# A change to a kernel

A Trainium2 kernel in Tile. Each change is traced through the code before it is run; then its result is given, and at the end why.

## The inputs

From the reference program:

~~~python
D_MODEL = 1024
BATCH = 1
SEQ = 512
DEPTH = 1
HEAD_DIM = 64
MIX_WIDTH = D_MODEL
N_HEADS_A = (MIX_WIDTH // 2) // HEAD_DIM
N_HEADS_B = (MIX_WIDTH // 2) // HEAD_DIM
D_NOPE = HEAD_DIM
D_ROPE = HEAD_DIM // 2
KV_RANK = 2 * HEAD_DIM
V_DIM = HEAD_DIM
IDX_HEADS = 8
IDX_DIM = HEAD_DIM
TOPK_MAX = 256
Q_BLOCK = 128
DILATED_PATTERNS = ((128, 1), (512, 4), (2048, 16))
CROSS_HEADS = 4
CROSS_HEAD_DIM = D_MODEL // CROSS_HEADS
MEM_TOKENS = 256
D_FF = 4 * D_MODEL
ROPE_THETA = 10000.0
NORM_EPS = 1e-6
IN_SIZES = (N_HEADS_A * D_NOPE,
            N_HEADS_A * D_ROPE,
            KV_RANK,
            D_ROPE,
            IDX_HEADS * IDX_DIM,
            IDX_DIM,
            IDX_HEADS,
            3 * N_HEADS_B * HEAD_DIM)
IN_COLS = 512 + 256 + 128 + 32 + 512 + 64 + 8 + 1536 if D_MODEL == 1024 else int(np.sum(IN_SIZES))
DEPTH_2 = 2
GRID_W = 64
CTX_LEN = 256
MIX_WIDTH_2 = D_MODEL
S5_WIDTH = (3 * MIX_WIDTH_2) // 4
S5_H = 16
S5_P = 64
CONV_K = 3
def setup_inputs(seed=0):
    out = dict(first_inputs(seed))
    for name, value in second_inputs(seed + 1).items():
        if name != "x":
            out[name + "_2"] = value
    return out
def setup_inputs(seed=0):
    import zlib
    import numpy as np
    out = dict(_drawn_inputs(seed))
    spreads = {}
    factors = {'norm_mix_g': 3.369,
     'kv_norm_g': 8.0,
     'norm_cross_g': 8.0,
     'norm_mem_g': 8.0,
     'norm_mlp_g': 3.66,
     'norm_final_g': 3.396,
     'ctx_2': 64.0,
     'c_ctx_2': 64.0,
     'norm_g_2': 8.0,
     'ada_b_2': 3.788,
     's5_lam_re_2': 64.0,
     's5_lam_im_2': 38.976,
     's5_log_step_2': 55.712,
     's5_b_re_2': 48.64,
     's5_b_im_2': 45.264,
     's5_c_re_2': 51.76,
     's5_c_im_2': 54.728,
     's5_d_2': 7.582,
     's5_glu_w_2': 2.945,
     's5_glu_b_2': 42.579,
     'pool_scale_2': 40.98,
     'final_g_2': 7.983}
    for name, (base, spread) in spreads.items():
        noise = np.random.default_rng([zlib.crc32(name.encode()), seed]).standard_normal(out[name].shape)
        drawn = base * np.exp(spread * noise) if base else spread * noise
        out[name] = __import__('jax').numpy.asarray(drawn.astype(out[name].dtype))
    for name, factor in factors.items():
        out[name] = (out[name] * factor).astype(out[name].dtype)
    return out
~~~

## The kernel

This version passes the check below. Parts that the changes do not touch are left out, as marked.

~~~python
import math
from itertools import chain
import numpy as np
import concourse.bass as bass
import concourse.tile as tile
from concourse import bacc, mybir
from concourse._compat import with_exitstack
from concourse.bass_utils import run_bass_kernel_spmd
from concourse.masks import make_identity
F32 = mybir.dt.float32
F32R = mybir.dt.float32r
AF = mybir.ActivationFunctionType
OP = mybir.AluOpType
AX = mybir.AxisListType
PSUM = bass.MemoryType.PSUM
S = 512
D = 1024
NB = S // 128
NEG = -1e30
TAKEN = -3e38
def shape_constants():
    f = np.float32
    c = {}
    def rope_tables(d):
        inv = np.power(f(10000.0), -np.arange(0, d, 2, dtype=f) / f(d)).astype(f)
        ang = (np.arange(S, dtype=f)[:, None] * inv[None, :]).astype(f)
        cos, sin = np.cos(ang), np.sin(ang)
        return np.concatenate([cos, cos], 1), np.concatenate([-sin, sin], 1)
# ... lines 29 to 67 left out
class Net:
    def __init__(self, ctx, tc, A, dbg=None):
        self.ctx, self.tc, self.nc, self.A = ctx, tc, tc.nc, A
        self._dbg = dbg or {}
        self.n = 0
    def dbg(self, name, ap):
        if name in self._dbg:
            self.nc.gpsimd.dma_start(self._dbg[name], ap)
    def nm(self, s):
        self.n += 1
        return f"{s}_{self.n}"
    def setup(self):
        ctx, tc, nc, A = self.ctx, self.tc, self.nc, self.A
        P = lambda name, bufs, **k: ctx.enter_context(tc.tile_pool(name=name, bufs=bufs, **k))
        self.const = P("const", 1)
        self.sm = P("sm", 8)
        self.wp = P("wp", 2)
        self.t4 = P("t4", 12)
        self.big = P("big", 9)
        self.ps = P("ps", 1, space=PSUM)
        self.dram = P("dram", 1, space=bass.MemoryType.DRAM)
        self.ident = self.const.tile([128, 128], F32, name="ident")
        make_identity(nc, self.ident)
        self.mhalf = self.const.tile([128, 1], F32, name="mhalf")
        nc.vector.memset(self.mhalf, -0.5)
        self.sides = []
        self.late = []
    def t4k(self, name):
        return self.t4.tile([128, D], F32, tag="t4", name=self.nm(name))
    def b8(self, name, shape, dtype=F32, pool=None):
        return (pool or self.big).tile(list(shape), dtype, tag="b8", name=self.nm(name))
    def wload(self, src, nk, cols, pool=False, tile=None):
        nc = self.nc
        if not isinstance(cols[0], tuple):
            cols = [cols]
        n = sum(b - a for a, b in cols)
        raw = self.wp.tile([128, nk, n], F32, tag="raw", name=self.nm("raw"))
        o = 0
        for a, b in cols:
            nc.sync.dma_start(raw[:, :, o:o + b - a], src[:, a:b].rearrange("(k p) n -> p k n", p=128))
            o += b - a
        tile = tile or (lambda what, *a: self.wp.tile(*a, tag=what, name=self.nm(what)))
        hi = tile("whi", [128, nk, n], F32R)
        nc.scalar.activation(hi, raw, AF.Copy)
        lo = tile("wlo", [128, nk, n], F32R)
        for k in range(0, nk, 2) if pool else ():
            nc.gpsimd.tensor_sub(lo[:, k:k + 2], raw[:, k:k + 2], hi[:, k:k + 2].bitcast(F32))
        if not pool:
            nc.vector.tensor_sub(lo, raw, hi.bitcast(F32))
        return hi, lo
    def bank(self, tag, bufs):
        return self.ps.tile([128, 512], F32, tag=tag, bufs=bufs, name=self.nm(tag))
    def mm(self):
        return self.bank("mm", 3)
    def trp(self):
        return self.bank("tr", 2)
    def behind(self, n=200):
        return self.tc.high_priority(offset=-n)
    def step(self):
        for side in self.sides:
            next(side, None)
    def after(self, n, f):
        self.late.append((n, f))
    def flush(self, all=False):
        late, self.late = self.late, []
        for n, f in late:
            if n == 1 or all:
                f()
            else:
                self.late.append((n - 1, f))
    def mm3(self, out, ks):
        nc = self.nc
        n = len(ks)
        for i, ((lh, ll), (rh, rl)) in enumerate(ks):
            nc.tensor.matmul(out, lh, rh, start=(i == 0), stop=False)
            nc.tensor.matmul(out, lh, rl, start=False, stop=False)
            nc.tensor.matmul(out, ll, rh, start=False, stop=(i == n - 1))
    def gemm_tok(self, hT, W, cols, evac, blocks=range(NB), pool=99, last=1, then=None, ready=()):
        nk = len(hT)
        nums = list(range(len(cols)))
        groups = [[n] for n in nums[:len(cols) - last]] + [nums[len(cols) - last:]]
        for g in groups:
            ws = [ready[n] if n < len(ready) else self.wload(W, nk, cols[n], n >= pool) for n in g]
            self.step()
            for i in blocks:
                for n, w in zip(g, ws):
                    c = cols[n]
                    self.tok(hT, w, i, c[0] if not isinstance(c[0], tuple) else c[0][0], evac)
                if then and g is groups[-1]:
                    then(i)
        if then:
            self.flush(True)
    def tok(self, hT, w, i, c, evac):
        wh, wl = w
        n = wh.shape[2]
        p = self.mm()[:, :n]
        t = slice(i * 128, i * 128 + 128)
        self.mm3(p, [((h[:, t], l[:, t]), (wh[:, k], wl[:, k])) for k, (h, l) in enumerate(hT)])
        self.flush()
        evac(i, c, n, p)
    def gemm_ch(self, hT, W, cols, evac, pool=99, first=0, ready=()):
        nk = len(hT)
        nt = hT[0][0].shape[1]
        nums = list(range(len(cols)))
        groups = ([(nums[:first], 2)] if first else []) + [([n], 1) for n in nums[first:]]
        for g, parts in groups:
            ws = [ready[n] if n < len(ready) else self.wload(W, nk, cols[n], n >= pool) for n in g]
            self.step()
            for q in range(parts):
                t = slice(q * nt // parts, (q + 1) * nt // parts)
                for n, (wh, wl) in zip(g, ws):
                    for m in range(wh.shape[2] // 128):
                        p = self.mm()[:, :nt // parts]
                        u = slice(m * 128, m * 128 + 128)
                        self.mm3(p, [((wh[:, k, u], wl[:, k, u]), (h[:, t], l[:, t])) for k, (h, l) in enumerate(hT)])
                        self.flush()
                        evac(cols[n][0] + m * 128, t, p)
    def row(self, ap, dst):
        self.nc.gpsimd.dma_start(dst, bass.AP(tensor=ap.tensor, offset=ap.offset, ap=[[0, 128], [1, dst.shape[1]]]))
        return dst
    def rms(self, x, n, junk, eps=1e-6):
        nc = self.nc
        ss = self.sm.tile([128, 1], F32, tag="ss", name=self.nm("ss"))
        nc.scalar.activation(junk, x, AF.Square, scale=1.0 / math.sqrt(n), accum_out=ss)
        r = self.sm.tile([128, 1], F32, tag="rinv", name=self.nm("rinv"))
        nc.gpsimd.tensor_scalar(r, ss, eps, 1.0, op0=OP.add, op1=OP.mult)
        nc.gpsimd.tensor_tensor(r, r, self.mhalf, op=OP.pow)
        return r
    def new_T(self, what, nk=8, nt=S, pool=None):
        per = 2048 // nt
        g = [(self.b8(what + "h", (128, per, nt), F32R, pool), self.b8(what + "l", (128, per, nt), F32R, pool))
             for _ in range(nk // per)]
        return g, [(h[:, k], l[:, k]) for h, l in g for k in range(per)]
    def to_T(self, h, parts, i, perm=False):
        nc = self.nc
        t = slice(i * 128, i * 128 + 128)
        per = parts[0][0].shape[1]
        nk = per * len(parts)
        for k0 in range(0, nk, 4):
            p = self.trp().rearrange("p (k t) -> p k t", t=128)
            for k in range(4):
                nc.tensor.transpose(p[:, k], h[:, (k0 + k) * 128:(k0 + k + 1) * 128], self.ident)
            hi, lo = parts[k0 // per]
            k = k0 % per
            if perm:
                f = lambda a: a[:, k:k + 4].rearrange("p a (k c) -> p a c k", k=8)[:, :, i * 16:i * 16 + 16]
                self.split(p.rearrange("p a (c k) -> p a c k", k=8), f(hi), f(lo))
            else:
                self.split(p, hi[:, k:k + 4, t], lo[:, k:k + 4, t])
    def split(self, src, hi, lo):
        self.nc.scalar.activation(hi, src, AF.Copy)
        self.nc.vector.tensor_sub(lo, src, hi.bitcast(F32))
    def norm_T(self, x, g, hT, i, shift=None, perm=False, wait=0):
        nc = self.nc
        h = self.t4k("h")
        r = self.rms(x, D, h)
        nc.vector.scalar_tensor_tensor(h, x, r, g, op0=OP.mult, op1=OP.mult)
        if shift is not None:
            nc.vector.tensor_add(h, h, shift)
        self.after(wait + 1, lambda: self.to_T(h, hT, i, perm))
        if not wait:
            self.flush()
    def gain_row(self, ap):
        return self.row(ap, self.t4k("gain"))
    def rope(self, src, dst, cos, sin, nh, d):
        nc = self.nc
        hd = d // 2
        n = nh * d
        t = self.t4k("rope")
        a = t[:, :n].rearrange("p (h d) -> p h d", d=d)
        b = t[:, 512:512 + n].rearrange("p (h d) -> p h d", d=d)
        nc.vector.tensor_mul(a, src, cos[:, None, :].to_broadcast([128, nh, d]))
        nc.vector.tensor_mul(b[:, :, :hd], src[:, :, hd:], sin[:, None, :hd].to_broadcast([128, nh, hd]))
        nc.vector.tensor_mul(b[:, :, hd:], src[:, :, :hd], sin[:, None, hd:].to_broadcast([128, nh, hd]))
        nc.vector.tensor_add(dst, a, b)
    def load_x(self):
        nc, A = self.nc, self.A
        x = []
        for i in range(NB):
            t = self.t4k("x")
            nc.sync.dma_start(t, A["x"][0, i * 128:(i + 1) * 128, :])
            x.append(t)
        return x
    def tr(self, srcs, dst, vec=False):
        nc = self.nc
        p = self.trp().rearrange("p (k t) -> p k t", t=128)[:, :len(srcs)]
        m = srcs[0].shape[1]
        for k, s in enumerate(srcs):
            nc.tensor.transpose(p[:m, k], s, self.ident)
        if vec:
            nc.vector.tensor_copy(dst, p[:m])
        else:
            nc.scalar.activation(dst, p[:m], AF.Copy)
    def proj(self):
        nc, A = self.nc, self.A
        W = A["w_in"][0]
        R3 = lambda p, d: p.rearrange("p (h d) -> p h d", d=d)
        ts = [slice(i * 128, i * 128 + 128) for i in range(NB)]
        g = self.gain_row(A["norm_mix_g"][0])
        hp, hT = self.new_T("hT")
        for i, x in enumerate(self.load_x()):
            self.norm_T(x, g, hp, i)
        tab = self.t4k("tab")
        rt = tab[:, :NB * 192].rearrange("p (i n) -> p i n", i=NB)
        nc.gpsimd.dma_start(rt, A["k_rope"].rearrange("(i p) n -> p i n", p=128))
        masks = self.t4k("masks")
        nc.gpsimd.dma_start(masks, A["k_masks"])
        self.dmask, self.cmask = masks[:, :512], masks[:, 512:]
        kvg = self.row(A["kv_norm_g"][0], tab[:, 768:896])
        c64 = [rt[:, i, 0:64] for i in range(NB)]
        s64 = [rt[:, i, 64:128] for i in range(NB)]
        c32 = [rt[:, i, 128:160] for i in range(NB)]
        s32 = [rt[:, i, 160:192] for i in range(NB)]
        kc = self.t4k("kc")
        ckvT, self.kiT = kc[:, :512], kc[:, 512:]
        self.kaT = [self.b8("kaT", (128, 4, 512)) for _ in range(2)]
        self.qaT = [self.b8("qaT", (128, 4, 512)) for _ in range(2)]
        self.kbT = self.b8("kbT", (128, 4, 512), pool=self.big2)
        self.qbT = self.b8("qbT", (128, 4, 512), pool=self.big2)
        self.va = self.b8("va", (128, NB, 512), pool=self.big2)
        self.vb = self.b8("vb", (128, NB, 512), pool=self.big2)
        self.madd = [self.cmask[:, 384:]] + [None] * 3
        iq = [None] + [self.t4k(f"iq{i}") for i in range(1, NB)]
        qiT = [None] + [R3(t[:, :512], 128) for t in iq[1:]]
        self.wi = [None] + [self.sm.tile([128, 8], F32, name=f"wi{i}", bufs=1) for i in range(1, NB)]
# ... lines 293 to 299 left out
        def sbuf(p, n):
            t = self.t4k("pe")
            nc.scalar.activation(t[:, :n], p, AF.Copy)
            return t[:, :n]
        def e_lat(i, c, n, p):
            p = sbuf(p, n)
            t = self.t4k("lat")
# ... lines 307 to 313 left out
            if i:
                nc.gpsimd.tensor_scalar(self.wi[i], p[:, 224:232], 8 ** -0.5 * 64 ** -0.5, 0.0, op0=OP.mult, op1=OP.add)
            def late():
                pp = self.trp()
                nc.tensor.transpose(pp[:, :128], ckv, self.ident)
                nc.tensor.transpose(pp[:32, 128:256], kr, self.ident)
                nc.tensor.transpose(pp[:, 256:384], t[:, 256:384], self.ident)
                nc.scalar.activation(kc.rearrange("p (a t) -> p a t", a=2)[:, :, ts[i]],
                                     pp.rearrange("p (a t) -> p a t", a=2)[:, :, :128], AF.Copy)
                for k in self.kaT:
                    nc.vector.tensor_copy(k[64:96, :, ts[i]], pp[:32, None, 128:256].to_broadcast([32, 4, 128]))
            self.after(1, late)
        def e_idx(i, c, n, p):
            if i == 0:
                return
            p = sbuf(p, n)
            t = self.t4k("qi")[:, :n]
            self.rope(R3(p, 64), R3(t, 64), c64[i], s64[i], 4, 64)
            h = (c - 928) // 128
            self.after(1, lambda: self.tr([t[:, :128], t[:, 128:]], qiT[i][:, h:h + 2]))
        self.gemm_tok(hT, W, [((768, 928), (1440, 1512))], e_lat)
        self.gemm_tok(hT, W, cols(928, 1440, 256), e_idx, blocks=range(1, NB))
        def e_b(dst, base):
            def f(i, c, n, p):
                h0 = (c - base) // 64
                t = self.t4k("qkb")[:, :256]
                self.rope(R3(sbuf(p, n), 64), R3(t, 64), c64[i], s64[i], 4, 64)
                self.step()
                self.after(1, lambda: self.tr([t[:, :128], t[:, 128:]], dst[:, h0 // 2:h0 // 2 + 2, ts[i]], vec=bool(i % 2)))
            return f
        def e_v(i, c, n, p):
            c -= 2536
            nc.scalar.activation(self.vb[:, i, c:c + n], p, AF.Copy)
            self.step()
        self.sides = [chain(*[self.index(i, qiT[i], iq[i][:, 512:]) for i in range(1, NB)])]
        self.gemm_tok(hT, W, cols(2024, 2536, 256), e_b(self.kbT, 2024), pool=0)
        self.gemm_tok(hT, W, cols(1512, 2024, 256), e_b(self.qbT, 1512), pool=0)
        self.gemm_tok(hT, W, cols(2536, 3048, 256), e_v, pool=0)
        self.ob = self.new_T("ob", nk=4)
        for i in range(NB):
            self.attend(i, 0)
        for _ in self.sides[0]:
            pass
        for a in range(4):
            p = self.mm()
            nc.tensor.matmul(p, wukT[:, a], ckvT, start=True, stop=True)
            k = self.kaT[a // 2]
            nc.scalar.activation(k[:64, 2 * (a % 2)], p[:64], AF.Copy)
            nc.vector.tensor_copy(k[:64, 2 * (a % 2) + 1], p[64:])
        for i in range(NB):
            p = self.mm()
            nc.tensor.matmul(p, ckvT[:, ts[i]], wuv.rearrange("p h v -> p (h v)"), start=True, stop=True)
            nc.scalar.activation(self.va[:, i], p, AF.Copy)
        def e_qr(i, c, n, p):
            t = self.t4k("qr")[:, :256]
            self.rope(R3(sbuf(p, n), 32), R3(t, 32), c32[i], s32[i], 8, 32)
            def late():
                pp = self.trp().rearrange("p (k t) -> p k t", t=128)
                for k in range(2):
                    nc.tensor.transpose(pp[:, k], t[:, k * 128:(k + 1) * 128], self.ident)
                for k in range(2):
                    for q in range(4):
                        dst, src = self.qaT[k][64:96, q, ts[i]], pp[q * 32:q * 32 + 32, k]
                        if q % 2:
                            nc.vector.tensor_copy(dst, src)
                        else:
                            nc.scalar.activation(dst, src, AF.Copy)
            self.after(1, late)
        def e_qn(c, t, p):
            q, h = self.qaT[c // 256], c // 64 % 4
            nc.scalar.activation(q[:64, h], p[:64], AF.Copy)
            nc.vector.tensor_copy(q[:64, h + 1], p[64:])
        self.gemm_tok(hT, W, [(512, 768)], e_qr, pool=0)
        self.gemm_ch(hT, W, cols(0, 512, 256), e_qn, pool=0)
        self.oa = self.new_T("oa", nk=4)
        for i in range(NB):
            self.attend(i, 1)
    def index(self, i, qiT, acc):
# ... lines 392 to 394 left out
        for h in range(8):
            p = self.bank("sc", 2)[:, :w]
            u = slice(64 * (h % 2), 64 * (h % 2) + 64)
            nc.tensor.matmul(p, qiT[u, h // 2], self.kiT[u, :w], start=True, stop=True)
            r = self.t4k("relu")[:, :w]
            nc.scalar.activation(r, p, AF.Relu)
# ... lines 401 to 404 left out
        for j in range(16):
            m8 = self.sm.tile([128, 8], F32, tag="m8", name=self.nm("m8"))
# ... lines 407 to 412 left out
    def soft(self, p, mask, scale, w):
        nc = self.nc
        t = self.t4k("soft")
        s, e = t[:, :w], t[:, 512:512 + w]
        st = self.sm.tile([128, 4], F32, tag="st", name=self.nm("st"))
        nc.vector.tensor_tensor_reduce(s, p, mask, scale=-scale, scalar=3e38, op0=OP.add, op1=OP.min,
                                       accum_out=st[:, 0:1])
        nc.scalar.activation(e, s, AF.Exp, bias=st[:, 0:1], scale=-1.0, accum_out=st[:, 1:2])
        nc.vector.reciprocal(st[:, 2:3], st[:, 1:2])
        nc.vector.tensor_scalar(e, e, st[:, 2:3], None, op0=OP.mult)
        return e
# ... lines 424 to 469 left out
    def add_to_x(self, i, c, n, p):
        self.nc.vector.tensor_add(self.x[i][:, c:c + n], p, self.x[i][:, c:c + n])
    def mem_norm(self):
        nc, A = self.nc, self.A
        g = self.gain_row(A["norm_mem_g"][0])
        mp, self.mT = self.new_T("mT", nt=256)
        for i in range(2):
            x = self.t4k("mem")
            nc.sync.dma_start(x, A["mem"][0, i * 128:(i + 1) * 128, :])
            self.norm_T(x, g, mp, i)
    def mem_path(self):
        nc, A = self.nc, self.A
        self.kcT = self.b8("kcT", (128, 8, 256), pool=self.big2)
        self.vc = self.b8("vc", (128, 2, 1024), pool=self.big2)
        W = A["w_kv_cross"][0]
        self.gemm_ch(self.mT, W, cols(0, D, 256), lambda c, t, p: nc.scalar.activation(self.kcT[:, c // 128], p, AF.Copy))
        self.gemm_tok(self.mT, W, cols(D, 2 * D, 256),
                      lambda i, c, n, p: nc.scalar.activation(self.vc[:, i, c - D:c - D + n], p, AF.Copy),
                      blocks=range(2), pool=0)
    def cross(self):
        nc, A = self.nc, self.A
        g = self.gain_row(A["norm_cross_g"][0])
        hp, hT = self.new_T("hc")
# ... lines 493 to 496 left out
        def e_q(c, t, p):
            k = c // 128
            nc.scalar.activation(qT[k // 4][:, k % 4], p, AF.Copy)
# ... lines 500 to 505 left out
        def weights(i, h):
            ts = slice(i * 128, i * 128 + 128)
            p = self.bank("sc", 2)[:, :256]
            for k in range(2):
                nc.tensor.matmul(p, qT[h // 2][:, 2 * (h % 2) + k, ts], self.kcT[:, 2 * h + k], start=(k == 0), stop=(k == 1))
            return self.soft(p, zero, 1.0 / 16, 256)
# ... lines 512 to 543 left out
        nc, A = self.nc, self.A
        hT = self.hm
# ... lines 546 to 554 left out
            def e_up(c, t, p):
                k = c // 128 % 4
                w = t.stop - t.start
                b = self.t4k("r")
                r, s = b[:, :w], b[:, 512:512 + w]
                nc.scalar.activation(r, p, AF.Relu)
                nc.gpsimd.tensor_mul(s, r, r)
                nc.scalar.activation(ap[0][:, k, t], r, AF.Square)
                nc.vector.tensor_sub(ap[1][:, k, t], s, ap[0][:, k, t].bitcast(F32))
# ... lines 564 to 566 left out
        for _ in self.sides.pop():
            pass
        return aT
    def first(self):
        A = self.A
        self.proj()
        self.x = self.load_x()
        self.vectors()
        self.sides = [self.ada()]
        self.gemm_tok(self.ob[1], A["w_out"][0][512:], cols(0, D, 512), self.add_to_x)
        self.mem_norm()
        self.cross()
    def ada(self):
        nc, A = self.nc, self.A
# ... lines 581 to 583 left out
        cond = self.const.tile([128, 2, 8], F32, name="cond")
        ones = self.const.tile([128, 32], F32, name="ones")
# ... lines 586 to 589 left out
        self.adaD = self.dram.tile([2, 6144], F32, name="adaD")
# ... lines 591 to 626 left out
    def ada_rows(self, v, layer):
        o = layer * 3072
        return self.row(self.adaD[v, o + D:o + 2 * D], self.t4k("G")), self.row(self.adaD[v, o:o + D], self.t4k("shift"))
    def chunk_major(self, p, UC, m0, n):
        nc = self.nc
        for m in range(128 // n):
            dst = UC[:n, :, m0 + m]
            src = p[m * n:(m + 1) * n].rearrange("p (g h) -> p g h", h=16)
            if m % 2:
                nc.vector.tensor_copy(dst, src)
            else:
                nc.scalar.activation(dst, src, AF.Copy)
    def ctx_norm(self):
        nc, A = self.nc, self.A
        G, shift = self.ada_rows(1, 0)
        hp, self.cT = self.new_T("cx", nt=256)
        for i in range(2):
            x = self.t4k("ctx")
            nc.sync.dma_start(x, A["ctx_2"][0, i * 128:(i + 1) * 128, :])
            self.norm_T(x, G, hp, i, shift, perm=True)
    def s5_inputs(self, hT, w, u, ctx):
        nc = self.nc
        n, nb = (32, 2) if ctx else (64, NB)
        UC = self.b8("UC", (128, 16, 8, 16))
# ... lines 651 to 664 left out
    def exp(self, x, scr, minus1):
        nc = self.nc
        V = nc.vector
# ... lines 668 to 684 left out
    def s5_load(self):
        nc, A = self.nc, self.A
        self.bb = bb = self.pp.tile([128, 2, 784], F32, tag="bb", bufs=1, name="bb")
        self.cp = cp = self.pp.tile([128, 2, 768], F32, tag="cp", bufs=1, name="cp")
# ... lines 689 to 708 left out
        self.ds = ds = self.pp.tile([64, 24], F32, tag="ds", bufs=1, name="ds")
# ... lines 710 to 715 left out
    def s5_tables(self):
        nc, A = self.nc, self.A
        V = nc.vector
        N = 48
# ... lines 720 to 731 left out
        R = lambda t: t.rearrange("p (g q) -> p g q", g=2)
# ... lines 733 to 769 left out
        pw = self.pp.tile([128, 864], F32, tag="pw", bufs=1, name="pw")[:, :864].rearrange("p (r e n) -> p r e n", r=2, e=9)
        kap = self.pp.tile([128, 2, 48], F32, tag="kap", bufs=1, name="kap")
# ... lines 772 to 786 left out
        self.s5A = self.const.tile([128, 2, 2, 24], F32, name="s5A")
        self.s5B = self.const.tile([128, 2, 2, 24], F32, name="s5B")
# ... lines 789 to 805 left out
    def s5_matrices(self, pw, kap):
        nc, A = self.nc, self.A
        P = nc.gpsimd
        V = nc.vector
        self.WinD = self.dram.tile([128, 24, 2, 2, 128], F32, name="WinD")
        self.ED = self.dram.tile([128, 24, 2, 2, 128], F32, name="ED")
        self.WD = self.dram.tile([48, 16, 240], F32, name="WD")
# ... lines 813 to 826 left out
        z0 = self.pp.tile([64, 24, 16], F32, tag="z0", bufs=1, name="z0")
        ds = self.ds
        for g in range(2):
            u = slice(32 * g, 32 * g + 32)
            V.tensor_mul(z0[u], self.ident[u, None, 32 * g:32 * g + 16].to_broadcast([32, 24, 16]),
                         ds[u, :, None].to_broadcast([32, 24, 16]))
        def cmul(e0, step, b, q, l0, n, minus):
            add, sub = (V.tensor_sub, V.tensor_add) if minus else (V.tensor_add, V.tensor_sub)
            lam, B, dst = [], [], []
# ... lines 836 to 887 left out
    def vectors(self):
        nc, A = self.nc, self.A
        t = self.t4k("vecs")[:32, :128]
        nc.gpsimd.dma_start(t[0:12], A["conv_w_2"][0].rearrange("k (a p) -> (k a) p", p=128))
        nc.gpsimd.dma_start(t[12:16], A["pool_scale_2"].rearrange("o (a p) -> (o a) p", p=128))
        nc.gpsimd.dma_start(t[16:22], A["s5_glu_b_2"].rearrange("o (a p) -> (o a) p", p=128))
        p = self.trp()
        nc.tensor.transpose(p[:, :22], t[:22], self.ident[:22, :22])
        v = self.const.tile([128, 22], F32, name="vecs")
        nc.vector.tensor_copy(v, p[:, :22])
        self.conv_w, self.pool_s, self.glu_b = v[:, 0:12], v[:, 12:16], v[:, 16:22]
    def prep(self):
        with self.tc.tile_pool(name="pp", bufs=7) as self.pp:
            yield from self.s5_load()
            tables = yield from self.s5_tables()
            yield
            yield
            yield from self.s5_matrices(*tables)
    def ptile(self, name):
        return self.pp.tile([128, 576], F32, tag="pp", name=self.nm(name))
    def nat(self, src, hi, lo):
        f = lambda a: a.rearrange("p (c k) -> p k c", k=8)
        return src.rearrange("p (k c) -> p k c", k=8), f(hi), f(lo)
    def gated(self, gate):
        nc = self.nc
        def f(i, c, n, p):
            t = self.t4k("gt")[:, :n]
            nc.vector.tensor_mul(t, p, gate[:, c:c + n])
            nc.vector.tensor_add(self.x[i][:, c:c + n], t, self.x[i][:, c:c + n])
        return f
    def even_in(self, aT, ws):
        nc, A = self.nc, self.A
        V = nc.vector
        W = A["even_w_in_2"][0]
        gf, G, shift = self.rows
        hp, hT = self.new_T("hl")
        def latent(i):
            x = self.x[i]
            self.dbg(f"x3{i}", x)
            r = self.rms(x, D, self.t4k("junk"))
            pos = self.t4k("pos")
            nc.sync.dma_start(pos, A["k_pos"][i * 128:(i + 1) * 128])
            V.scalar_tensor_tensor(x, x, r, gf, op0=OP.mult, op1=OP.mult)
            V.tensor_add(x, x, pos)
            self.dbg(f"xl{i}", x)
            self.norm_T(x, G, hp, i, shift, perm=True, wait=2 + 2)
        self.gemm_tok(aT, A["w_down"][0][7 * 512:], cols(0, D, 512), self.add_to_x, last=2, then=latent)
        U = [self.b8("U", (128, 16, 128)) for _ in range(3)]
        ws = ws + [self.wload(W, 8, (512, 768))]
        for ctx, h in ((True, self.cT), (False, hT)):
            for w, u in zip(ws, U):
                self.s5_inputs(h, w, u, ctx)
        return hT, U
    def even(self, hT, U, vpool):
        nc, A = self.nc, self.A
        V = nc.vector
        W = A["even_w_in_2"][0]
        St = vpool.tile([128, 96, 2, 2, 24], F32, name="St")
        fl = St.rearrange("p s d r g -> p (s d r g)")
        def steps(d, j0, dj, n, g0, gn, swap):
            a = ((95 - j0) * 96 + 48 if d else j0 * 96) + g0
            ap = [list(fl.ap[0]), [-96 * dj if d else 96 * dj, n], [-24 if swap else 24, 2], [1, gn]]
            return bass.AP(tensor=fl.tensor, offset=fl.offset + a + (24 if swap else 0), ap=ap)
        def tree(g0, gn):
            mt = [self.t4k("tree"), self.t4k("tree")]
            for lev in range(5):
                h = 1 << lev
                n = 16 // h
                for d in range(2):
# ... lines 957 to 964 left out
                    V.tensor_mul(m1, a, steps(d, h - 1, 2 * h, n, g0, gn, False))
                    V.tensor_mul(m2, b, steps(d, h - 1, 2 * h, n, g0, gn, True))
                    V.tensor_add(m1, m1, dst)
                    V.tensor_add(dst, m1, m2)
        for gp in range(24):
            o, l = divmod(gp, 8)
            if gp % 2 == 0:
                win = self.t4k("win").rearrange("p (j d r n) -> p j d r n", j=2, d=2, r=2)
                nc.sync.dma_start(win, self.WinD[:, gp:gp + 2])
            p = self.bank("sc", 2)[:, :384].rearrange("p (r n) -> p r n", r=4)
            for d in range(2):
                for r in range(2):
                    for g in range(2):
                        nc.tensor.matmul(p[64 * g:64 * g + 64, 2 * d + r], win[:, gp % 2, d, r, 64 * g:64 * g + 64],
                                         U[o][:, 8 * g + l, 32 * d:32 * d + 96], start=True, stop=True)
            dst = St[:, :, :, :, gp].rearrange("p s d r -> p (d r) s")
            if gp % 2 and gp < 16:
                V.tensor_copy(dst, p)
            else:
# ... lines 984 to 986 left out
        def at(j, swap=False):
            a0, a1 = j * 96, (95 - j) * 96 + 48
            ap = [list(fl.ap[0]), [a1 - a0, 2], [-24, 2] if swap else [24, 2], [1, 24]]
            return bass.AP(tensor=fl.tensor, offset=fl.offset + a0 + (24 if swap else 0), ap=ap)
        m1, m2 = self.t4k("scan")[:, :192].rearrange("p (m d r g) -> m p d r g", m=2, d=2, r=2)
        for j in range(32, 96):
            V.tensor_mul(m1, self.s5A, at(j - 1))
            V.tensor_mul(m2, self.s5B, at(j - 1, swap=True))
            V.tensor_add(m1, m1, at(j))
            V.tensor_add(at(j), m1, m2)
        sz = [self.b8("sz", (128, 4, 512)) for _ in range(2)]
        def e_z(c, ts, p):
            k = (c - D) // 128
            nc.scalar.activation(sz[k // 4][:, k % 4], p, AF.Silu)
        ub = [self.t4.tile([128, NB, 256], F32R, tag="t4", name=self.nm("ub")) for _ in range(2)]
        def pool_split(src, hi, lo):
            nc.scalar.activation(hi, src, AF.Copy)
            nc.gpsimd.tensor_sub(lo, src, hi.bitcast(F32))
        def e_ub(i, c, n, p):
            t = self.t4k("ubf")[:, :n]
            nc.scalar.activation(t, p, AF.Copy)
            pool_split(t, ub[0][:, i], ub[1][:, i])
        self.gemm_tok(hT, W, [(768, 1024)], e_ub, pool=0)
        self.gemm_ch(hT, W, cols(D, 2 * D, 256), e_z, pool=0)
        YCs = []
        for o in range(3):
            T = self.b8("T", (128, 16, 128))
            for k in range(8):
                src = bass.AP(tensor=self.WD.tensor, offset=self.WD.offset + o * 16 * 3840 + (7 - k) * 16,
                              ap=[[240, 16], [3840, 16], [1, 128]])
                nc.sync.dma_start(T[k * 16:(k + 1) * 16], src)
            YCs.append(self.t4k("YC").rearrange("p (k l h) -> p k l h", k=8, h=16))
            for l0 in (0, 4):
                p = self.bank("sc", 2).rearrange("p (l n) -> p l n", l=4)
                for l in range(4):
                    for g in range(2):
                        k = 8 * g + l0 + l
                        nc.tensor.matmul(p[64 * g:64 * g + 64, l], U[o][:, k, 32:96], T[:, k], start=True, stop=True)
                nc.scalar.activation(YCs[o][:, :, l0:l0 + 4].rearrange("p k l h -> p l k h"),
                                     p.rearrange("p l (k h) -> p l k h", h=16), AF.Copy)
        yp1, yT1 = self.new_T("y", nk=4)
        fw = self.t4k("fw")
        fb, cc = fw[:, 0:256].rearrange("p (m n) -> p m n", m=2), fw[:, 256:512]
        nc.gpsimd.memset(fb, 0.0)
        nc.gpsimd.dma_start(cc, A["k_chan"])
        for g in range(4):
            q = slice(64 * (g % 2), 64 * (g % 2) + 64)
            nc.gpsimd.dma_start(fb[q, g // 2, q], A["fnet_w_2"][0, g])
        p = self.trp()
        for tr in range(2):
            for m in range(2):
                k = 2 * tr + m
                nc.tensor.matmul(p[:, k * 128:(k + 1) * 128], cc[:, tr * 128:(tr + 1) * 128], fb[:, m], start=True, stop=True)
        w12 = fw[:, 512:1024]
        nc.scalar.activation(w12, p, AF.Copy)
        pq = []
        for tr in range(2):
            wh, wl = self.wload(A["k_dft"][tr], 4, (0, 512), True)
            t = self.t4k("pq")
            for m in range(2):
                p = self.mm()
                u = slice(m * 128, m * 128 + 128)
                self.mm3(p, [((ub[0][:, i, u], ub[1][:, i, u]), (wh[:, i], wl[:, i])) for i in range(NB)])
                nc.scalar.activation(t[:, m * 512:m * 512 + 512], p, AF.Copy)
            pq.append(t)
        for m in range(2):
            p = self.mm()
            for tr in range(2):
                k = 2 * tr + m
                nc.tensor.matmul(p, w12[:, k * 128:(k + 1) * 128], pq[tr][:, m * 512:(m + 1) * 512],
                                 start=(tr == 0), stop=(tr == 1))
            t = self.t4k("fy")[:, :512]
            nc.scalar.activation(t, p, AF.Copy)
            nc.gpsimd.tensor_mul(t, t, sz[1][:, 2 + m])
            pool_split(*self.nat(t, yp1[0][0][:, 2 + m], yp1[0][1][:, 2 + m]))
        ga = []
        for o in range(3):
            YC = YCs[o]
            for l0 in (0, 4):
                p = self.bank("sc", 2).rearrange("p (l n) -> p l n", l=4)
                for j in range(4):
                    l = l0 + j
                    gp = o * 8 + l
                    if j % 2 == 0:
                        E = self.t4k("E").rearrange("p (j d r n) -> p j d r n", j=2, d=2, r=2)
                        nc.sync.dma_start(E, self.ED[:, gp:gp + 2])
                    for d in range(2):
                        s0 = 1 if d else 31
                        for r in range(2):
                            for g in range(2):
                                q = slice(64 * g, 64 * g + 64)
                                nc.tensor.matmul(p[q, j], St[q, s0:s0 + 64, d, r, gp], E[q, j % 2, d, r],
                                                 start=(d == 0 and r == 0), stop=(d == 1 and r == 1))
                dst = YC[:, :, l0:l0 + 4].rearrange("p k l h -> p l k h")
                V.tensor_add(dst, p.rearrange("p l (k h) -> p l k h", h=16), dst)
            g_o = self.t4k("ga")
            ga.append(g_o)
            for k0 in (0, 4):
                p = self.trp()
                for k in range(4):
                    nc.tensor.transpose(p[:, k * 128:(k + 1) * 128], YC[:, k0 + k].rearrange("p l h -> p (l h)"), self.ident)
                nc.scalar.activation(g_o.rearrange("p (g k c) -> p k g c", g=2, k=8)[:, k0:k0 + 4],
                                     p.rearrange("p (k g c) -> p k g c", k=4, g=2), AF.Gelu_apprx_tanh)
        gT = []
        (gh, gl), = self.new_T("ga", nk=4)[0]
        gh2, gl2 = [self.t4.tile([128, 2, 512], F32R, tag="t4", name=self.nm("ga")) for _ in range(2)]
        for o, (hi, lo) in enumerate(((gh[:, 0:2], gl[:, 0:2]), (gh[:, 2:4], gl[:, 2:4]), (gh2, gl2))):
            self.split(ga[o].rearrange("p (g t) -> p g t", g=2), hi, lo)
            gT += [(hi[:, g], lo[:, g]) for g in range(2)]
        yp0, yT0 = self.new_T("y", nk=4)
        yp, yT = yp0 + yp1, yT0 + yT1
        def e_glu(c, ts, p):
            k = c // 128
            t = self.t4k("sg")[:, :512]
            nc.scalar.activation(t, p, AF.Sigmoid, bias=self.glu_b[:, k:k + 1])
            nc.gpsimd.tensor_mul(t, t, ga[k // 2][:, (k % 2) * 512:(k % 2) * 512 + 512])
            nc.gpsimd.tensor_mul(t, t, sz[k // 4][:, k % 4])
            hi, lo = yp[k // 4]
            self.split(*self.nat(t, hi[:, k % 4], lo[:, k % 4]))
        self.gemm_ch(gT, A["s5_glu_w_2"][0], cols(0, 768, 256), e_glu)
        return yT
    def odd(self, ye, big3):
        nc, A = self.nc, self.A
        V = nc.vector
        W = A["odd_w_in_2"][0]
        ws = [self.wload(W, 8, (0, 256), tile=lambda *a: self.b8(*a, pool=big3))]
        gate = self.row(self.adaD[0, 2 * D:3 * D], self.t4k("gate"))
        G, shift = self.ada_rows(0, 1)
        hp, hT = self.new_T("h2")
        self.gemm_tok(ye, A["even_w_out_2"][0], cols(0, D, 256), self.gated(gate), last=2,
                      then=lambda i: self.norm_T(self.x[i], G, hp, i, shift, wait=2))
        u = self.b8("pu", (128, NB, 512), pool=big3)
        def e_u(i, c, n, p):
            nc.scalar.activation(u[:, i, c:c + n], p, AF.Copy)
        self.gemm_tok(hT, W, cols(0, 512, 256), e_u, ready=ws)
        sz = [self.b8("sz", (128, 4, 512), pool=big3 if k else None) for k in range(2)]
        def e_z(c, ts, p):
            k = (c - 2048) // 128
            nc.scalar.activation(sz[k // 4][:, k % 4], p, AF.Silu)
        self.gemm_ch(hT, W, cols(2048, 3072, 256), e_z)
        yp, yT = self.new_T("y2", nk=4)
        yp2, yT2 = self.new_T("y2", nk=4, pool=big3)
        pw = self.t4k("poolw")[:, :512].rearrange("p (g n) -> p g n", g=4)
        nc.gpsimd.dma_start(pw, A["pool_w_2"][0].rearrange("g c d -> c g d"))
        for g in range(4):
            kp = self.t4k("band")[:, :576].rearrange("p (i n) -> p i n", i=NB)
            nc.gpsimd.dma_start(kp, A["k_pool"].rearrange("p (i g n) -> p i g n", i=NB, g=4)[:, :, g])
            p = self.mm()
            for i in range(NB):
                c0, c1 = max(i * 128 - 8, 0), min(i * 128 + 136, S)
                o = c0 - (i * 128 - 8)
                nc.tensor.matmul(p[:, c0:c1], u[:, i, g * 128:(g + 1) * 128], kp[:, i, o:o + c1 - c0],
                                 start=(i == 0), stop=(i == NB - 1), skip_group_check=True)
            t = self.t4k("pool")
            nc.scalar.activation(t[:, :512], p, AF.Copy)
            self.flush()
            def late(g=g, t=t):
                p = self.mm()
                nc.tensor.matmul(p, pw[:, g], t[:, :512], start=True, stop=True)
                V.scalar_tensor_tensor(t[:, 512:], p, self.pool_s[:, g:g + 1], sz[0][:, g], op0=OP.mult, op1=OP.mult)
                self.split(t[:, 512:], yp[0][0][:, g], yp[0][1][:, g])
            self.after(1, late)
        cg = self.b8("cg", (128, 4, 512))
        cv = self.b8("cv", (128, 4, 512))
        def e_c(c, ts, p):
            nc.scalar.activation(cg[:, c // 128 - 4], p, AF.Copy)
        def e_x(c, ts, p):
            k = c // 128 - 8
            t = self.t4k("conv")
            o = cv[:, k]
            V.memset(t[:, 0:1], 0.0)
            V.memset(t[:, 513:514], 0.0)
            V.tensor_mul(t[:, 1:513], p, cg[:, k])
            w = lambda j: self.conv_w[:, 4 * j + k:4 * j + k + 1]
            nc.scalar.activation(o, t[:, 1:513], AF.Copy, scale=w(1))
            V.scalar_tensor_tensor(o, t[:, 0:512], w(0), o, op0=OP.mult, op1=OP.add)
            V.scalar_tensor_tensor(o, t[:, 2:514], w(2), o, op0=OP.mult, op1=OP.add)
            nc.gpsimd.tensor_mul(o, o, sz[1][:, k])
        def e_b(c, ts, p):
            k = c // 128 - 12
            t = self.t4k("yd")[:, :512]
            V.tensor_mul(t, p, cv[:, k])
            self.split(t, yp2[0][0][:, k], yp2[0][1][:, k])
        self.gemm_ch(hT, W, cols(512, 1024, 256), e_c)
        self.gemm_ch(hT, W, cols(1024, 1536, 256), e_x)
        self.gemm_ch(hT, W, cols(1536, 2048, 256), e_b)
        gate = self.row(self.adaD[0, 3072 + 2 * D:3072 + 3 * D], self.t4k("gate"))
        self.gemm_tok(yT + yT2, A["odd_w_out_2"][0], cols(0, D, 256), self.gated(gate), last=2)
    def finish(self):
        nc, A = self.nc, self.A
        g = self.gain_row(A["final_g_2"])
        for i in range(NB):
            t = self.t4k("out")
            r = self.rms(self.x[i], D, t)
            nc.vector.scalar_tensor_tensor(t, self.x[i], r, g, op0=OP.mult, op1=OP.mult)
            nc.sync.dma_start(A["out"][0, i * 128:(i + 1) * 128, :], t)
    def run(self):
        tc = self.tc
        self.setup()
        with tc.tile_pool(name="big2", bufs=4) as self.big2:
            self.first()
        aT = self.mlp()
        with tc.tile_pool(name="wx", bufs=2) as wx:
            held = lambda what, *a: wx.tile(*a, tag=what, name=self.nm(what))
            ws = [self.wload(self.A["even_w_in_2"][0], 8, c, True, held) for c in cols(0, 512, 256)]
            S = self.even_in(aT, ws)
        with tc.tile_pool(name="st", bufs=1) as vpool:
            ye = self.even(*S, vpool)
        with tc.tile_pool(name="big3", bufs=4) as big3:
            self.odd(ye, big3)
        self.finish()
def cols(a, b, n):
    return [(c, min(c + n, b)) for c in range(a, b, n)]
NAMES = ("x mem norm_mix_g w_in kv_norm_g w_uk w_uv w_out norm_cross_g norm_mem_g w_q_cross w_kv_cross w_o_cross "
         "norm_mlp_g w_up w_down norm_final_g c_2 ctx_2 c_ctx_2 norm_g_2 ada_w_2 ada_b_2 even_w_in_2 even_w_out_2 "
         "s5_lam_re_2 s5_lam_im_2 s5_log_step_2 s5_b_re_2 s5_b_im_2 s5_c_re_2 s5_c_im_2 s5_d_2 s5_glu_w_2 s5_glu_b_2 "
         "fnet_w_2 odd_w_in_2 odd_w_out_2 pool_w_2 pool_scale_2 conv_w_2 final_g_2").split()
@with_exitstack
def tile_kernel(ctx, tc, A):
    Net(ctx, tc, A).run()
def kernel(**inputs):
    arrays = {n: np.asarray(inputs[n]) for n in NAMES}
    arrays.update(shape_constants())
    nc = bacc.Bacc("TRN2", target_bir_lowering=False, num_devices=1)
    A = {n: nc.dram_tensor(n + "_dram", list(a.shape), mybir.dt.from_np(a.dtype), kind="ExternalInput").ap()
         for n, a in arrays.items()}
    A["out"] = nc.dram_tensor("out_0_dram", [1, S, D], F32, kind="ExternalOutput").ap()
    with tile.TileContext(nc) as tc:
        tile_kernel(tc, A)
    r = run_bass_kernel_spmd(nc, [{n + "_dram": a for n, a in arrays.items()}], core_ids=[0])
    return r.results[0]["out_0_dram"]
~~~

## The check

Each version is built for the chip and then run in the instruction-level simulator with its race detector on. The run must end, and the outputs must be finite and agree with the reference within bounds. A version can fail by a data race, a semaphore race, a deadlock, NaN or inf, wrong values, a read of memory that it has not written, or a refusal by the build. The simulator fills memory that was never written with NaN and refuses most reads of bytes that still belong to an earlier tile. Tile gives a tile its slot at its first write; tiles of one tag take their slots in the order in which the code first writes them, while other ready work may be reordered; a deadlock over slots is found when the kernel is built. The race detector takes semaphore waits and drains, with what follows from them, as order. Queue order serves between TensorE's matmuls and transposes, except in the row-tile case below; on another engine it does not order a compute instruction's write after an earlier compute instruction's read, whatever the distance. It also counts as data races, when nothing orders them, two engines on one PSUM bank and 32-partition quadrant, reads included; two matmuls from different row tiles of one tiling mode into one bank and quadrant; and two Pool instructions in which different Q7 cores both read or both write the same 16 partitions, the cores being counted from each operand's start partition. A wait on an engine's compute instruction covers its earlier compute instructions. Most reads of SBUF or PSUM bytes last written under another tensor's name are refused, padding included.

## Change 1, to the kernel above

~~~diff
--- before.py
+++ after.py
@@ -223,7 +223,7 @@
         r = self.rms(x, D, h)
         nc.vector.scalar_tensor_tensor(h, x, r, g, op0=OP.mult, op1=OP.mult)
         if shift is not None:
-            nc.vector.tensor_add(h, h, shift)
+            (nc.gpsimd if i < NB - 1 else nc.vector).tensor_add(h, h, shift)
         self.after(wait + 1, lambda: self.to_T(h, hT, i, perm))
         if not wait:
             self.flush()
@@ -331,7 +331,7 @@
             self.rope(R3(p, 64), R3(t, 64), c64[i], s64[i], 4, 64)
             h = (c - 928) // 128
             self.after(1, lambda: self.tr([t[:, :128], t[:, 128:]], qiT[i][:, h:h + 2]))
-        self.gemm_tok(hT, W, [((768, 928), (1440, 1512))], e_lat)
+        self.gemm_tok(hT, W, [((768, 928), (1440, 1512))], e_lat, pool=0)
         self.gemm_tok(hT, W, cols(928, 1440, 256), e_idx, blocks=range(1, NB))
         def e_b(dst, base):
             def f(i, c, n, p):
@@ -1007,24 +1007,9 @@
             nc.scalar.activation(t, p, AF.Copy)
             pool_split(t, ub[0][:, i], ub[1][:, i])
         self.gemm_tok(hT, W, [(768, 1024)], e_ub, pool=0)
-        self.gemm_ch(hT, W, cols(D, 2 * D, 256), e_z, pool=0)
-        YCs = []
-        for o in range(3):
-            T = self.b8("T", (128, 16, 128))
-            for k in range(8):
-                src = bass.AP(tensor=self.WD.tensor, offset=self.WD.offset + o * 16 * 3840 + (7 - k) * 16,
-                              ap=[[240, 16], [3840, 16], [1, 128]])
-                nc.sync.dma_start(T[k * 16:(k + 1) * 16], src)
-            YCs.append(self.t4k("YC").rearrange("p (k l h) -> p k l h", k=8, h=16))
-            for l0 in (0, 4):
-                p = self.bank("sc", 2).rearrange("p (l n) -> p l n", l=4)
-                for l in range(4):
-                    for g in range(2):
-                        k = 8 * g + l0 + l
-                        nc.tensor.matmul(p[64 * g:64 * g + 64, l], U[o][:, k, 32:96], T[:, k], start=True, stop=True)
-                nc.scalar.activation(YCs[o][:, :, l0:l0 + 4].rearrange("p k l h -> p l k h"),
-                                     p.rearrange("p l (k h) -> p l k h", h=16), AF.Copy)
-        yp1, yT1 = self.new_T("y", nk=4)
+        zc = cols(D, 2 * D, 256)
+        self.gemm_ch(hT, W, zc[3:], e_z, pool=0)
+        yf = [self.t4.tile([128, 2, 512], F32R, tag="t4", name=self.nm("yf")) for _ in range(2)]
         fw = self.t4k("fw")
         fb, cc = fw[:, 0:256].rearrange("p (m n) -> p m n", m=2), fw[:, 256:512]
         nc.gpsimd.memset(fb, 0.0)
@@ -1058,7 +1043,31 @@
             t = self.t4k("fy")[:, :512]
             nc.scalar.activation(t, p, AF.Copy)
             nc.gpsimd.tensor_mul(t, t, sz[1][:, 2 + m])
-            pool_split(*self.nat(t, yp1[0][0][:, 2 + m], yp1[0][1][:, 2 + m]))
+            pool_split(*self.nat(t, yf[0][:, m], yf[1][:, m]))
+        self.gemm_ch(hT, W, zc[:3], e_z, pool=0)
+        YCs = []
+        for o in range(3):
+            T = self.b8("T", (128, 16, 128))
+            for k in range(8):
+                src = bass.AP(tensor=self.WD.tensor, offset=self.WD.offset + o * 16 * 3840 + (7 - k) * 16,
+                              ap=[[240, 16], [3840, 16], [1, 128]])
+                nc.sync.dma_start(T[k * 16:(k + 1) * 16], src)
+            YCs.append(self.t4k("YC").rearrange("p (k l h) -> p k l h", k=8, h=16))
+            for l0 in (0, 4):
+                p = self.bank("sc", 2).rearrange("p (l n) -> p l n", l=4)
+                for l in range(4):
+                    for g in range(2):
+                        k = 8 * g + l0 + l
+                        nc.tensor.matmul(p[64 * g:64 * g + 64, l], U[o][:, k, 32:96], T[:, k], start=True, stop=True)
+                nc.scalar.activation(YCs[o][:, :, l0:l0 + 4].rearrange("p k l h -> p l k h"),
+                                     p.rearrange("p l (k h) -> p l k h", h=16), AF.Copy)
+        gate = self.row(self.adaD[0, 2 * D:3 * D], self.t4k("gate"))
+        def e_part(i, c, n, p):
+            t = self.t4k("part")[:, :n]
+            nc.scalar.activation(t, p, AF.Copy)
+            nc.gpsimd.tensor_mul(t, t, gate[:, c:c + n])
+            nc.gpsimd.tensor_add(self.x[i][:, c:c + n], t, self.x[i][:, c:c + n])
+        self.gemm_tok([(yf[0][:, m], yf[1][:, m]) for m in range(2)], A["even_w_out_2"][0][768:], cols(0, D, 512), e_part, pool=0)
         ga = []
         for o in range(3):
             YC = YCs[o]
@@ -1067,34 +1076,36 @@
                 for j in range(4):
                     l = l0 + j
                     gp = o * 8 + l
-                    if j % 2 == 0:
-                        E = self.t4k("E").rearrange("p (j d r n) -> p j d r n", j=2, d=2, r=2)
-                        nc.sync.dma_start(E, self.ED[:, gp:gp + 2])
+                    if j == 0:
+                        E = self.b8("E", (128, 4, 2, 2, 128))
+                        nc.sync.dma_start(E, self.ED[:, gp:gp + 4])
                     for d in range(2):
                         s0 = 1 if d else 31
                         for r in range(2):
                             for g in range(2):
                                 q = slice(64 * g, 64 * g + 64)
-                                nc.tensor.matmul(p[q, j], St[q, s0:s0 + 64, d, r, gp], E[q, j % 2, d, r],
+                                nc.tensor.matmul(p[q, j], St[q, s0:s0 + 64, d, r, gp], E[q, j, d, r],
                                                  start=(d == 0 and r == 0), stop=(d == 1 and r == 1))
                 dst = YC[:, :, l0:l0 + 4].rearrange("p k l h -> p l k h")
                 V.tensor_add(dst, p.rearrange("p l (k h) -> p l k h", h=16), dst)
-            g_o = self.t4k("ga")
-            ga.append(g_o)
-            for k0 in (0, 4):
-                p = self.trp()
-                for k in range(4):
-                    nc.tensor.transpose(p[:, k * 128:(k + 1) * 128], YC[:, k0 + k].rearrange("p l h -> p (l h)"), self.ident)
-                nc.scalar.activation(g_o.rearrange("p (g k c) -> p k g c", g=2, k=8)[:, k0:k0 + 4],
-                                     p.rearrange("p (k g c) -> p k g c", k=4, g=2), AF.Gelu_apprx_tanh)
+            self.flush()
+            ga.append(self.t4k("ga"))
+            def late(g_o=ga[o], YC=YC):
+                for k0 in (0, 4):
+                    p = self.trp()
+                    for k in range(4):
+                        nc.tensor.transpose(p[:, k * 128:(k + 1) * 128], YC[:, k0 + k].rearrange("p l h -> p (l h)"), self.ident)
+                    nc.scalar.activation(g_o.rearrange("p (g k c) -> p k g c", g=2, k=8)[:, k0:k0 + 4],
+                                         p.rearrange("p (k g c) -> p k g c", k=4, g=2), AF.Gelu_apprx_tanh)
+            self.after(1, late)
+        self.flush()
         gT = []
         (gh, gl), = self.new_T("ga", nk=4)[0]
         gh2, gl2 = [self.t4.tile([128, 2, 512], F32R, tag="t4", name=self.nm("ga")) for _ in range(2)]
         for o, (hi, lo) in enumerate(((gh[:, 0:2], gl[:, 0:2]), (gh[:, 2:4], gl[:, 2:4]), (gh2, gl2))):
             self.split(ga[o].rearrange("p (g t) -> p g t", g=2), hi, lo)
             gT += [(hi[:, g], lo[:, g]) for g in range(2)]
-        yp0, yT0 = self.new_T("y", nk=4)
-        yp, yT = yp0 + yp1, yT0 + yT1
+        yp, yT = self.new_T("y", nk=8)
         def e_glu(c, ts, p):
             k = c // 128
             t = self.t4k("sg")[:, :512]
@@ -1104,16 +1115,15 @@
             hi, lo = yp[k // 4]
             self.split(*self.nat(t, hi[:, k % 4], lo[:, k % 4]))
         self.gemm_ch(gT, A["s5_glu_w_2"][0], cols(0, 768, 256), e_glu)
-        return yT
-    def odd(self, ye, big3):
+        return yT[:6], gate
+    def odd(self, ye, gate, big3):
         nc, A = self.nc, self.A
         V = nc.vector
         W = A["odd_w_in_2"][0]
         ws = [self.wload(W, 8, (0, 256), tile=lambda *a: self.b8(*a, pool=big3))]
-        gate = self.row(self.adaD[0, 2 * D:3 * D], self.t4k("gate"))
         G, shift = self.ada_rows(0, 1)
         hp, hT = self.new_T("h2")
-        self.gemm_tok(ye, A["even_w_out_2"][0], cols(0, D, 256), self.gated(gate), last=2,
+        self.gemm_tok(ye, A["even_w_out_2"][0][:768], cols(0, D, 256), self.gated(gate), last=2,
                       then=lambda i: self.norm_T(self.x[i], G, hp, i, shift, wait=2))
         u = self.b8("pu", (128, NB, 512), pool=big3)
         def e_u(i, c, n, p):
@@ -1193,7 +1203,7 @@
         with tc.tile_pool(name="st", bufs=1) as vpool:
             ye = self.even(*S, vpool)
         with tc.tile_pool(name="big3", bufs=4) as big3:
-            self.odd(ye, big3)
+            self.odd(*ye, big3)
         self.finish()
 def cols(a, b, n):
     return [(c, min(c + n, b)) for c in range(a, b, n)]
~~~

### Trace

**1. The hunks, in order.**
- `norm_T`: the `shift` add on `h` (tag `t4`) moves to GpSimd for i = 0..2.
- `proj`: the `e_lat` weight's `wlo` subtract moves to GpSimd, shape [128, 8, 232].
- `even`, first: `gemm_ch` runs only `zc[3:]`; the `T`/`YC` block and `yp1` leave; two `t4` F32R tiles `yf` appear.
- `even`, second: `pool_split` writes `yf`; then `zc[:3]`, the `T`/`YC` block, `gate` (`t4`), and a new `gemm_tok` with `e_part` on rows 768: of `even_w_out_2`.
- `E` becomes a `b8` tile of four groups; transposes and Gelu are deferred through `after`/`flush`.
- `yp` becomes `new_T("y", nk=8)`.
- `even` returns `yT[:6], gate`; `odd` uses rows `[:768]`; `run` unpacks.

**2. `norm_T`.** `h` and `shift` are SBUF fp32 [128, 1024], both from partition 0, so each Q7 core reads and writes its own 16 partitions. Vector writes `h`, Pool reads and writes it, TensorE reads it in `to_T`; all go through one tile, and Tile generates those waits. Closed by the shared tile `h`.

**3. `e_lat` with `pool=0`.** `n >= pool` holds for n = 0; k runs 0, 2, 4, 6 and `lo[:, k:k + 2]` covers all 8 rows. `raw`, `hi` and `lo` are SBUF. Nothing is left unwritten.

**4. Is `sz` written before each read?** `zc[3:]` = [(1792, 2048)], so `e_z` gets c = 1792, 1920, k = 6, 7, writing `sz[1][:, 2]` and `sz[1][:, 3]`. The Fourier branch reads `sz[1][:, 2 + m]`, exactly these. `zc[:3]` gives c = 1024..1664, k = 0..5. `e_glu` reads k = 0..5 later. All covered. In `gemm_ch` with one column group, `nums` = [0], `ready` is empty.

**5. `yf`.** [128, 2, 512] × 4 B = 4096 B, equal to the `t4` slot. `yf[0][:, m]` is [128, 512]; `nat` splits 512 as (c k) with k = 8. m = 0, 1 writes both halves of hi (Scalar) and lo (Pool) before the new matmuls.

**6. The partial output projection.** `nk` = 2; `src[:, a:b]` has 256 rows, `(k p)` gives k = 2; `raw` is [128, 2, 512], 4 KiB, below the 8 KiB of the largest other loads. The loop `range(0, 2, 2)` fills `lo`. `groups` = [[0], [1]]. Rows 768..1023 are old chunks 6, 7, which were `yp1[..][:, 2 + m]`. `e_part` leaves PSUM via Scalar; Pool then touches only SBUF `t`, `gate`, `self.x[i]`, which respects the Trainium skill (PSUM — Partial Sum Buffer): GpSimd has no PSUM access. Columns `c:c + n` are 0:512 and 512:1024. Then x + gate·P₆₇ + gate·P₀₅ equals the old sum up to rounding. `self.x` is not read between here and `odd`. `gate` keeps the slice `adaD[0, 2 * D:3 * D]`, written during `first` or `mlp`, by the generator `ada`.

**7. `b8` slots (9) through `even`.** On entry: `hT` 4, `U` 3, total 7; `cT` and `aT` are finished.
- `sz[1]` first write: 8. `sz[0]` first write in `zc[:3]`: 9.
- `hT`'s last read is the final matmul of `zc[:3]`. That needs weights in `wp`, `mm` banks and `sz` writes, none waiting on `T`. Is the sync queue blocked by `T[0]`? The `zc` loads come earlier in the code, and Tile grants the slot in its schedule. After release: 5.
- `T` one at a time: 6; `U[o]` frees after its matmuls. After o = 2: only `sz`, 2.
- `E`: 4·2·2·128·4 = 8192 B, one slot; six of them, each freed after 32 matmuls.
- `gh`, `gl`: 4. `yp`: `per` = 4, two pairs, total 8.
- In `odd`: `yp` 4 + `h2` 4 = 8.

No cycle forms.

**8. `t4` slots (12).** `self.x` holds 4. `gf`, `G`, `shift` end with `latent`; `tree` and `win` end before the scan can finish.
- The scan tile: 5. `ub` 2: 7, plus `ubf` transient 8. `fw` 8, `pq` 10; `ub` frees after the `pq` matmuls: 8. `fy` 9, `yf` 11, second `fy` 12 at most. Then `fw`, `pq`, `fy` free: x 4, scan 1, `yf` 2 = 7.
- `YC` three: 10. `gate`: 11. `part`: 12, eight trips sharing the last slot, each freed by its Pool add. It fits even with the scan live. `yf` frees after the last `tok`.
- Then x 4, `YC` 3, `gate` 1 = 8. `ga[0]` 9, `YC[0]` frees; likewise o = 1, 2; end: x 4, `gate`, `ga` 3 = 8.
- `gh2`, `gl2`: 10; `sg`: 11, 12. Previously 9 plus `sg`. One slot suffices for progress.
- In `odd`: x, `gate`, `G`, `shift` = 7, as before, plus `gt` and up to four `h`: 12.

Does the `odd` peak differ? `gate` was live there already, so the count is unchanged. `gate`'s early DMA depends on the first write of `YC[2]`, which needs only `T`, `U`.

**9. `E` indexing.** gp = o·8 + l0: first 0:4, middle 12:16, last 20:24 of 24. `E[q, j, d, r]` for j = 0..3 is group gp. Shape [128, 4, 2, 2, 128] matches `ED[:, gp:gp + 4]`.

**10. Row tiles in the `E` matmuls.** g = 0 uses operand partitions 0..63 and g = 1 uses 64..127, into one `sc` bank. The outputs `p[q, j]` are quadrants 0–1 and 2–3, disjoint, so the check's bank-and-quadrant rule is not met. With `E` now resident for four j, the writes stay on those quadrants. Each j group completes, start to stop, before the next start; a start clears bits, not data.

**11. Deferred `late`.** `self.late` is empty on entry (`even_in` ends its `then` with `flush(True)`). o = 0: flush nothing, queue late₀. o = 1: late₀ runs after `YC[1]`'s adds. o = 2: late₁ runs. The trailing `self.flush()` runs late₂ (n == 1) before `split(ga[o])`. Defaults `g_o=ga[o], YC=YC` bind per trip. `trp()` tiles are made inside `late`; two `tr` banks alternate, each read only by Scalar. First writes `ga[0]`, `ga[1]`, `ga[2]` follow code order.

**12. `yp` partly written.** `e_glu` c = 0..640 gives k = 0..5: `yp[0]` rows 0..3, `yp[1]` rows 0, 1. Rows 2, 3 of `yp[1]` stay unwritten, and `yT[:6]` excludes them. In `odd`, `nk` = 6, `[:768]` gives k = 6, `raw` [128, 6, 256]; the Vector subtract covers it whole. `last=2` holds two weights against `wp` bufs 2.

**13. Space and Pool neighbours.** No pool gains bytes: tags and slot sizes are unchanged. The two Pool instructions in `e_part` work on [128, n] from partition 0, same core per partition. Lines 984 to 986 and part of `tree` are left out.

**14. Weighing.** No unwritten read, wrong index or illegal operand appears. The riskiest places are the slot counts: `t4` reaches 12 of 12 at `part`, closed by the `nc.gpsimd.tensor_add(self.x[i]...)` that frees it without needing another slot; `b8` reaches 9 of 9, closed by `zc[:3]` standing before the `T` loads. A build deadlock is the remaining possibility; the forecast is a pass.

Verdict before the run: it passes the check (chance of passing: 80 in 100).

### Result

The version passed the check.

## Why change 1 passed

A near version deadlocked:

~~~text
DeadlockException: Deadlock detected!
Tile yl_1616_10150 (needed by I-10243, InstTensorTensor from kernel.py::1004) is waiting for a slot of tag 'b8' of pool 'big' (bufs=9); all of that tag's slots are held by U_1515_8719, U_1516_8720, U_1517_8721, hlh_1461_8463, hlh_1463_8465, hll_1462_8464, hll_1464_8466, sz_1596_9960, yh_1615_10149.
Tile whi_1696_10806 (needed by I-10807, InstActivation from kernel.py::111) is waiting for a slot of tag 'whi' of pool 'wp' (bufs=2); all of that tag's slots are held by whi_1641_10315, whi_1646_10376.
[cut]
~~~

From that version to this one (the hunks that bear on the fault; 6 others are left out):

~~~diff
--- before.py
+++ after.py
@@ -1010,5 +1010,5 @@
         zc = cols(D, 2 * D, 256)
         self.gemm_ch(hT, W, zc[3:], e_z, pool=0)
-        yp1, yT1 = self.new_T("y", nk=4)
+        yf = [self.t4.tile([128, 2, 512], F32R, tag="t4", name=self.nm("yf")) for _ in range(2)]
         fw = self.t4k("fw")
         fb, cc = fw[:, 0:256].rearrange("p (m n) -> p m n", m=2), fw[:, 256:512]
@@ -1044,5 +1044,5 @@
             nc.scalar.activation(t, p, AF.Copy)
             nc.gpsimd.tensor_mul(t, t, sz[1][:, 2 + m])
-            pool_split(*self.nat(t, yp1[0][0][:, 2 + m], yp1[0][1][:, 2 + m]))
+            pool_split(*self.nat(t, yf[0][:, m], yf[1][:, m]))
         self.gemm_ch(hT, W, zc[:3], e_z, pool=0)
         YCs = []
~~~

The tightest place is tag `b8` of pool `big`, 9 slots (`P("big", 9)`). Moving `zc[:3]` and the `T` block behind the Fourier branch keeps the four `hT` tiles and three `U` tiles live through that branch. `sz[1]` makes 8, and `sz[0]`, first written in `zc[:3]`, takes the ninth. Then `hT` frees and `T` gets a slot. This fits because `yf = [self.t4.tile([128, 2, 512], F32R, tag="t4", ...` keeps the Fourier output out of `b8`.

The near version has `yp1, yT1 = self.new_T("y", nk=4)`, two `b8` tiles that `pool_split` writes before `zc[:3]`. The message lists nine holders: three `U`, two `hlh`, two `hll`, `sz_1596_9960` and `yh_1615_10149`. `yl_1616_10150` needs a tenth, for I-10243 at line 1004, the `nc.gpsimd.tensor_sub` in `pool_split`. No holder can leave: `hT` waits on `zc[:3]`, whose `e_z` needs `sz[0]`; `U` waits on `T`; both are `b8` tiles written later. The `whi` wait is likely a consequence.

The rule comes from the check's description, not a skill page: a slot is given at first write, in code order within a tag. The count of 9 comes from the code and the message. In the kernel before the change, all of `sz` and the `T` block came before `yp1`'s first write. The deadlock arises at build and gives no program. A chip run of this version: not run.

The trace in hindsight. Step 7 decided it: `hT` 4, `U` 3, `sz` 2 give 9 of 9, and the message's holders confirm the 4 and the 3. Step 14 credits "`zc[:3]` standing before the `T` loads" and never names the `t4` tag of `yf` as the guard; the near version had that same order and deadlocked. Some parts rested on left-out lines: step 6 ("written during `first`", in `ada`), step 8 (where `tree` is called) and step 11 (an empty `self.late`, though `s5_inputs` is partly unseen). The pass settles step 14's doubt of a build deadlock at the `t4` and `b8` peaks.

To carry over. When a change moves the last reader of long-lived tiles later, count that tag's slots at every first write up to the new release point, and check that the releasing code needs no slot taken by a tile written in between.
